# A change to a kernel

A Trainium2 kernel in raw Bass. Each change is traced through the code before it is run; then its result is given, and at the end why.

## The inputs

From the reference program:

~~~python
D_MODEL = 1024
BATCH = 1
SEQ = 512
DEPTH = 2
DEC_BATCH = 8
DEC_SEQ = 1
PAST_LEN = 2048
PAGE_SIZE = 128
N_EVEN = (DEPTH + 1) // 2
N_ODD = DEPTH // 2
MIX_WIDTH = D_MODEL
CONV_CH = MIX_WIDTH // 2
CONV_WIDTH = 31
NSA_HEADS = 8
NSA_KV_HEADS = 2
NSA_GROUP = NSA_HEADS // NSA_KV_HEADS
NSA_HD = (MIX_WIDTH - CONV_CH) // NSA_HEADS
CMP_BLOCK = 32
SEL_BLOCK = 64
SEL_RATIO = SEL_BLOCK // CMP_BLOCK
TOP_N = 16
WINDOW = 512
Q_BLOCK = 128
FORCE_SCORE = 1.0e4
NUM_BUCKETS = 32
MAX_DISTANCE = 1024
MLSTM_HEADS = 4
MLSTM_DK = D_MODEL // MLSTM_HEADS
MLSTM_DV = D_MODEL // MLSTM_HEADS
MLSTM_CHUNK = 64
MEM_TOKENS = 256
X_HEADS = 4
X_HD = D_MODEL // X_HEADS
D_FF = 2816
N_EXPERTS = 8
TOP_K = 2
D_FF_EXPERT = D_FF // TOP_K
RMS_EPS = 1e-6
LN_EPS = 1e-5
NEG = -1e30
IN_EVEN = 2 * CONV_CH + NSA_HEADS * NSA_HD + 6 * NSA_KV_HEADS * NSA_HD + 3 * NSA_HEADS
IN_ODD = 2 * MLSTM_HEADS * MLSTM_DK + 2 * MLSTM_HEADS * MLSTM_DV + 2 * MLSTM_HEADS
~~~

The reference program's inputs, by name, type and shape:

~~~text
x_prompt: float32 [1, 512, 1024]
x_sample: float32 [8, 1, 1024]
mem_prompt: float32 [1, 256, 1024]
cache_conv: float32 [1, 8, 30, 512]
cache_nsa_pages: float32 [1, 160, 128, 4, 2, 64]
cache_nsa_window: float32 [1, 8, 512, 2, 2, 64]
state_mlstm_c: float32 [1, 8, 4, 256, 256]
state_mlstm_n: float32 [1, 8, 4, 256]
state_mlstm_m: float32 [1, 8, 4]
cache_mem_kv: float32 [2, 8, 256, 2, 4, 256]
page_table: int32 [8, 16]
rel_bias: float32 [32, 8]
norm_mix: float32 [2, 1024]
norm_xattn: float32 [2, 1024]
norm_mem: float32 [2, 1024]
norm_ffn: float32 [2, 1024]
norm_final: float32 [1024]
w_in_even: float32 [1, 1024, 2328]
w_out_even: float32 [1, 1024, 1024]
conv_w: float32 [1, 31, 512]
conv_b: float32 [1, 512]
conv_ln_g: float32 [1, 512]
conv_ln_b: float32 [1, 512]
nsa_cmp_pe: float32 [1, 2, 32, 64]
nsa_cmp_w: float32 [1, 2, 32, 64, 64]
w_in_odd: float32 [1, 1024, 4104]
mlstm_b_i: float32 [1, 4]
mlstm_b_f: float32 [1, 4]
mlstm_norm: float32 [1, 1024]
w_out_odd: float32 [1, 1024, 1024]
xattn_wq: float32 [2, 1024, 1024]
xattn_wkv: float32 [2, 1024, 2048]
xattn_wo: float32 [2, 1024, 1024]
ffn_w_gu: float32 [1, 1024, 5632]
ffn_w_dn: float32 [1, 2816, 1024]
router_w: float32 [1, 1024, 8]
router_b: float32 [1, 8]
expert_w_gu: float32 [1, 8, 1024, 2816]
expert_w_dn: float32 [1, 8, 1408, 1024]
~~~

## The kernel

This version passes the check below. Parts that the changes do not touch are left out, as marked.

~~~python
import math
from contextlib import ExitStack
import numpy as np
import concourse.bass as bass
from concourse import mybir
F32 = mybir.dt.float32
BF16 = mybir.dt.bfloat16
F16 = mybir.dt.float16
I32 = mybir.dt.int32
U32 = mybir.dt.uint32
ALU = mybir.AluOpType
ACT = mybir.ActivationFunctionType
AX = mybir.AxisListType.X
P = 128
D = 1024
DC = D // P
S = 512
NB = 8
T = S + NB
HT = T // 2
# ... lines 21 to 23 left out
PAST = 2048
PAGE = 128
PAGES = PAST // PAGE
CMP = 32
CONV_W = 31
CONV_C = 4
GLP = CONV_W - 1 + S
GLW = GLP + NB * CONV_W
# ... lines 32 to 35 left out
SLOTS = 2
SLOT = 4096
UNITS = 2
TB = 104
TBN = T // TB
VEC = {}
# ... lines 42 to 45 left out
    VEC[_n] = _at
    _at += _w
VECW = _at
# ... lines 49 to 82 left out
def body(nc, I, O, ctx):
    def sb(name, shape, dt=F32):
        return ctx.enter_context(nc.sbuf_tensor(name, shape, dt))
    sems = {}
    def sem(name):
        if name not in sems:
            sems[name] = ctx.enter_context(nc.semaphore(name))
        return sems[name]
    X = sb("residual", [P, DC, T])
# ... lines 92 to 96 left out
    vec = sb("vectors", [P, VECW])
# ... lines 98 to 108 left out
    pages = sb("page_table", [1, NB * PAGES], I32)
    small = sb("small", [P, 256])
    eps = sb("eps", [P, 2])
    sq = sb("squares", [P, 2, T])
# ... lines 113 to 128 left out
    def parts_at(lo, kc, n=T):
        return at(lo, kc * n).bitcast(BF16).rearrange("p (t k n) -> p t k n", t=2, k=kc)
    def slot_view(s, *shape, rows=P):
        n = int(np.prod(shape))
        v = ring[0:rows, s, 0:n]
        if len(shape) == 2:
            v = v.rearrange("p (a b) -> p a b", a=shape[0])
        if len(shape) == 3:
            v = v.rearrange("p (a b c) -> p a b c", a=shape[0], b=shape[1])
        return v
    GL = at(0, CONV_C, GLW)
# ... lines 140 to 145 left out
    CA = at(22224, CONV_C, T)
# ... lines 147 to 161 left out
    SPT = at(10416, 16, 64)
# ... lines 163 to 194 left out
    CMB = at(15760, TBN, 8)
# ... lines 196 to 222 left out
    def counter():
        counts = {}
        def add(name, n=1):
# ... lines 226 to 234 left out
    stream, parted = [], []
    def weights(tag, src, chunks, kc, per):
        for c in range(0, chunks, per):
            n = min(per, chunks - c)
            parted.append(len(stream))
            stream.append((tag, [(lambda s, n=n: slot_view(s, n, kc * P),
                                  src[c:c + n].rearrange("c p n -> p c n"), None)]))
    def plan():
        weights("in_even", I["w_in_even"][0:16], 16, DC, 4)
        for v in range(2):
            stream.append(("cmp_w", [(lambda s: slot_view(s, CMP, P), I["cmp_w"][:, v], None)]))
        weights("in_even", I["w_in_even"][16:19], 3, DC, 4)
        for b in range(NB):
            parted.append(len(stream))
            stream.append(("cmp", [(lambda s, g=g: slot_view(s, PAGES, 2 * P)[:, g, :], None, (b * PAGES + g, 0, 256))
                                   for g in range(PAGES)]))
        stream.append(("win", [(lambda s: slot_view(s, NB, S), I["win_k"].rearrange("b p n -> p b n"), None)]))
# ... lines 252 to 261 stand in the diff
                weights("in_odd_g", I["w_in_odd"][0:1], 1, DC, 1)
                for h in range(NH):
                    weights("in_odd", I["w_in_odd"][1 + 8 * h:9 + 8 * h], 8, DC, 4)
# ... lines 265 to 267 left out
            for kv in range(2):
                for b in range(0, NB, 2):
                    stream.append(("memkv", [(lambda s: slot_view(s, 2, 2048),
# ... lines 271 to 281 left out
    for n in range(len(stream)):
        if n not in ahead:
            order.append(n)
        if n in parted and n + 1 < len(stream) and n + 1 not in parted:
            later = [m for m in parted if m > n]
            order += later[:1]
            ahead.update(later[:1])
    weight_tags = {stream[n][0] for n in parted}
    stream = [stream[n] for n in order]
# ... lines 291 to 306 stand in the diff
                   (relx, I["relx"]), (rb, I["router_b"]), (gate_b, I["gate_b"])]
    STEPS = QB * 8
    def step(i):
        return i // 8, i // 4 % 2, i // 2 % 2, i % 2
    block = ctx.enter_context(nc.Block())
    def col(name, c=0, rows=P):
        return vec[0:rows, VEC[name] + c:VEC[name] + c + 1]
# ... lines 314 to 318 left out
    def _(sp):
        sp.dma_start(pages[:, :], I["page_table"]).then_inc(sem("pages_in"), 16)
        sp.wait_ge(sem("pages_in"), 16)
        for n, (tag, moves) in enumerate(stream):
# ... lines 323 to 329 stand in the diff
                    src = I["pages"][bass.ds(number, 1), :, lo:lo + w].rearrange("a p n -> p (a n)")
                sp.dma_start(dst(s), src).then_inc(sem(f"slot_ready{s}"), 16)
    @block.gpsimd
    def _(pool):
        due = counter()
        stores = [0]
        def load(dst, src, name):
            pool.dma_start(dst, src).then_inc(sem(name), 16)
        def store(dst, src):
            stores[0] += 16
            pool.dma_start(dst, src).then_inc(sem("stored"), 16)
# ... lines 341 to 343 left out
        for dst, src in const_loads:
            load(dst[:, :], src, "consts_in")
# ... lines 346 to 348 left out
        for c in range(CONV_C):
            load(GL[:, c, GLP:GLW].rearrange("p (b w) -> p b w", b=NB)[:, :, 0:CONV_W - 1], I["cache_conv"][:, c], "conv_in")
        load(TOH, I["c_toep"], "toep_in")
        pool.wait_ge(sem("glu_done"), due("glu_done", CONV_C))
        store(O["conv_p"], GL[:, :, S:GLP])
        for c in range(CONV_C):
            store(O["conv_s"][:, c], GL[:, c, GLP:GLW].rearrange("p (b w) -> p b w", b=NB)[:, :, 1:CONV_W])
# ... lines 356 to 358 left out
        store(O["win_v_s"][:, 0:S - 1, :], I["win_v"][:, 1:S, :])
        with nc.allow_non_contiguous_dma(reason="one new column per sample"):
# ... lines 361 to 369 left out
        pool.wait_ge(sem("attention_over"), due("attention_over"))
        load(OHP, I["c_past"], "past_in")
        pool.wait_ge(sem("gates_tok"), due("gates_tok"))
# ... lines 373 to 378 stand in the diff
            pool.wait_ge(sem("mkv_done"), due("mkv_done"))
            store(O["mem_kv"][l], MK)
            stored()
# ... lines 382 to 409 left out
    def _(pe):
        due = counter()
        take_unit = {"vector": turns(psum_v), "scalar": turns(psum_s)}
        taken, parts_used = [0], [0]
        mm = nc.tensor.matmul
        def next_slot(tag):
            n = cached[taken[0]]
            assert stream[n][0] == tag, (stream[n][0], tag)
            taken[0] += 1
            return n % SLOTS, landed[n]
        def over_features(rhs, kc, who, n=T):
            pe.wait_ge(sem(f"{who}_unit_free"), due(f"{who}_unit_free"))
            u = take_unit[who]()
            for a in range(2):
                lo, w = (a * HT, HT) if n == T else (a * n // 2, n // 2)
                for k in range(kc):
                    ins = mm(u[:, a * 512:a * 512 + w], ones[:, :], rhs[:, k, lo:lo + w], start=(k == 0), stop=(k == kc - 1))
            ins.then_inc(sem(f"{who}_unit_ready"), 1)
        def norm(n=T, kc=DC):
            pe.wait_ge(sem("vector_unit_free"), due("vector_unit_free"))
            u = take_unit["vector"]()
            w = n // 2
            for k in range(kc):
                pe.wait_ge(sem("square"), due("square"))
                for a in range(2):
                    ins = mm(u[:, a * 512:a * 512 + w], ones[:, :], sq[:, k % 2, a * w:a * w + w],
# ... lines 436 to 438 left out
            ins.then_inc(sem("vector_unit_ready"), 1)
        def project(src, chunks, kc, per, readers, n=T, cols=P, wait_chunks=None):
            w = n // 2 if n == T else n
            for c in range(chunks):
                if c % per == 0:
                    pe.wait_ge(sem("parts_ready"), due("parts_ready"))
                    wt = parts[:, parts_used[0] % 2, :, 0:per * kc * P].rearrange("p t (c k m) -> p t c k m", c=per, k=kc)
                    parts_used[0] += 1
                pe.wait_ge(sem(f"{readers[c]}_unit_free"), due(f"{readers[c]}_unit_free"))
                u = take_unit[readers[c]]()
                for a in range(n // w):
                    for k in range(kc):
                        if wait_chunks and c == 0 and a == 0:
                            pe.wait_ge(sem(wait_chunks), due(wait_chunks))
                        for i, j in ((0, 0), (0, 1), (1, 0)):
# ... lines 454 to 463 stand in the diff
        pe.wait_ge(sem("consts_in"), 16 * (len(const_loads) + 2))
        pe.wait_ge(sem("ones_set"), due("ones_set"))
# ... lines 466 to 476 left out
        pe.wait_ge(sem("vector_unit_free"), due("vector_unit_free"))
        u = take_unit["vector"]()
        compress(u, lambda v: slice(v, v + 1), lambda x, v, j: PEP[:, x, v, j:j + 1]).then_inc(sem("vector_unit_ready"), 1)
        pe.wait_ge(sem("kv_ready"), due("kv_ready"))
        pe.wait_ge(sem("vector_unit_free"), due("vector_unit_free"))
        u = take_unit["vector"]()
        compress(u, lambda v: slice(v * 16, v * 16 + 16), lambda x, v, j: KVP[:, x, v, j:S:CMP]).then_inc(sem("vector_unit_ready"), 1)
        for b in range(NB):
            pe.wait_ge(sem("parts_ready"), due("parts_ready"))
            pg = parts[:, parts_used[0] % 2, :, :].rearrange("p t (g v c j) -> p t g v c j", g=PAGES, v=2, j=CMP)
            parts_used[0] += 1
            pe.wait_ge(sem("vector_unit_free"), due("vector_unit_free"))
            u = take_unit["vector"]()
            compress(u, lambda v: slice(v * 64, v * 64 + 64), lambda x, v, j: pg[:, x, :, v, :, j]).then_inc(sem("vector_unit_ready"), 1)
            pe.wait_ge(sem("vector_unit_ready"), due("vector_unit_free", 0))
            pe.sem_inc(sem("parts_free"), 1)
# ... lines 493 to 520 left out
        pe.wait_ge(sem("vector_unit_free"), due("vector_unit_free"))
# ... lines 522 to 525 left out
        ins.then_inc(sem("vector_unit_ready"), 1)
# ... lines 527 to 529 left out
            pe.wait_ge(sem("vector_unit_free"), due("vector_unit_free"))
# ... lines 531 to 535 left out
            ins.then_inc(sem("vector_unit_ready"), 1)
# ... lines 537 to 546 left out
            pe.wait_ge(sem("vector_unit_free"), due("vector_unit_free"))
# ... lines 548 to 551 left out
            ins.then_inc(sem("vector_unit_ready"), 1)
# ... lines 553 to 573 left out
            pe.wait_ge(sem("vector_unit_free"), due("vector_unit_free"))
# ... lines 575 to 581 left out
            ins.then_inc(sem("vector_unit_ready"), 1)
# ... lines 583 to 588 left out
        pe.wait_ge(sem("vector_unit_free"), due("vector_unit_free"))
# ... lines 590 to 592 left out
        ins = mm(u[0:64, 0:64], rel64, oh[:, CMP - 1:PAST:CMP], start=False, stop=True)
        ins.then_inc(sem("vector_unit_ready"), 1)
        pe.wait_ge(sem("cmp_s"), due("cmp_s"))
        pe.wait_ge(sem("vector_unit_free"), due("vector_unit_free"))
        u = take_unit["vector"]()
        ins = mm(u[0:16, 0:64], group[:, :], SCM[:, 1, :], start=True, stop=True)
        ins.then_inc(sem("vector_unit_ready"), 1)
        s, filled = next_slot("win")
        pe.wait_ge(sem(f"slot_ready{s}"), filled)
        wk = slot_view(s, NB, S)
# ... lines 603 to 614 left out
        pe.sem_inc(sem(f"slot_free{s}"), 1)
        pe.wait_ge(sem("vector_unit_free"), due("vector_unit_free"))
        u = take_unit["vector"]()
        us = [u]
        pe.wait_ge(sem("vector_unit_free"), due("vector_unit_free"))
        u = take_unit["vector"]()
        us += [u]
        banks = [us[i // 2][0:64, (i % 2) * 512:(i % 2) * 512 + 512] for i in range(4)]
        for b in range(NB):
# ... lines 624 to 629 stand in the diff
            if b % 2:
                ins.then_inc(sem(f"slot_free{s}"), 1)
        pe.wait_ge(sem("sel_mask"), due("sel_mask"))
        for i in range(4):
            mm(banks[i], rel64, oh[:, i * 512:(i + 1) * 512], start=False, stop=False)
            ins = mm(banks[i], groupT[:, :], SELN[:, i * 8:i * 8 + 8].rearrange("p (a b) -> p a b", b=1).broadcast_to([16, 8, 64]),
                     start=False, stop=True)
            if i % 2:
                ins.then_inc(sem("vector_unit_ready"), 1)
# ... lines 639 to 641 left out
        for g in range(PAGES):
# ... lines 643 to 648 left out
            nc.tensor.transpose(u[:, g * 64:(g + 1) * 64], SW[:, g * P:(g + 1) * P], ident[0:64, 0:64])
        nc.tensor.transpose(u[:, 256:320], SCM[:, :, :].rearrange("p a b -> p (a b)"), ident[0:64, 0:64])
        for v in range(2):
# ... lines 652 to 663 stand in the diff
                mm(o[:, r], wv[:, b, g, :], WPT[:, g, r], start=(g == 0), stop=False)
# ... lines 665 to 684 stand in the diff
            norm(MEM)
            project(MH, 16, DC, 4, ["scalar"] * 16, n=MEM, wait_chunks="normed")
# ... lines 687 to 697 left out
                pe.wait_ge(sem("vector_unit_free"), due("vector_unit_free"))
# ... lines 699 to 703 left out
                ins.then_inc(sem("vector_unit_ready"), 1)
# ... lines 705 to 716 left out
                pe.wait_ge(sem("vector_unit_free"), due("vector_unit_free"))
# ... lines 718 to 723 left out
                ins.then_inc(sem("vector_unit_ready"), 1)
            pe.wait_ge(sem("qxp_ready"), due("qxp_ready"))
            pe.wait_ge(sem("vector_unit_free"), due("vector_unit_free"))
            u = take_unit["vector"]()
            for b in range(NB):
                if b % 2 == 0:
                    s, filled = next_slot("memkv")
                    pe.wait_ge(sem(f"slot_ready{s}"), filled)
# ... lines 732 to 735 left out
                if b == NB - 1:
                    ins.then_inc(sem("vector_unit_ready"), 1)
                    pe.wait_ge(sem("vector_unit_ready"), due("vector_unit_free", 0))
                    pe.sem_inc(sem(f"slot_free{s}"), 1)
                elif b % 2:
                    ins.then_inc(sem(f"slot_free{s}"), 1)
            pe.wait_ge(sem("xs_probs"), due("xs_probs"))
            pe.wait_ge(sem("vector_unit_free"), due("vector_unit_free"))
# ... lines 744 to 746 left out
            ins.then_inc(sem("vector_unit_ready"), 1)
            pe.wait_ge(sem("xs_T"), due("xs_T"))
            pe.wait_ge(sem("vector_unit_free"), due("vector_unit_free"))
            u = take_unit["vector"]()
            for b in range(NB):
                if b % 2 == 0:
                    s, filled = next_slot("memkv")
                    pe.wait_ge(sem(f"slot_ready{s}"), filled)
# ... lines 755 to 759 left out
                if b == NB - 1:
                    ins.then_inc(sem("vector_unit_ready"), 1)
                    pe.wait_ge(sem("vector_unit_ready"), due("vector_unit_free", 0))
                    pe.sem_inc(sem(f"slot_free{s}"), 1)
                elif b % 2:
                    ins.then_inc(sem(f"slot_free{s}"), 1)
# ... lines 766 to 790 left out
            pe.wait_ge(sem("vector_unit_free"), due("vector_unit_free"))
# ... lines 792 to 795 left out
            ins.then_inc(sem("vector_unit_ready"), 1)
            for sb_ in range(QB):
                pe.wait_ge(sem("vector_unit_free"), due("vector_unit_free"))
# ... lines 799 to 802 left out
                ins.then_inc(sem("vector_unit_ready"), 1)
            pe.wait_ge(sem("st_ready"), due("st_ready"))
            for part in range(3):
                pe.wait_ge(sem("vector_unit_free"), due("vector_unit_free"))
# ... lines 807 to 810 left out
                ins.then_inc(sem("vector_unit_ready"), 1)
            pe.wait_ge(sem("vector_unit_free"), due("vector_unit_free"))
            u = take_unit["vector"]()
            ins = mm(u[:, 0:S], pick[:, h, :], FM[0:4, 5, 0:S], start=True, stop=True)
            ins.then_inc(sem("vector_unit_ready"), 1)
# ... lines 816 to 827 left out
                    pe.wait_ge(sem("vector_unit_free"), due("vector_unit_free"))
# ... lines 829 to 833 left out
                    ins.then_inc(sem("vector_unit_ready"), 1)
            pe.wait_ge(sem("nq_ready"), due("nq_ready"))
            pe.wait_ge(sem("vector_unit_free"), due("vector_unit_free"))
# ... lines 837 to 839 left out
            ins.then_inc(sem("vector_unit_ready"), 1)
# ... lines 841 to 847 left out
        pe.wait_ge(sem("vector_unit_free"), due("vector_unit_free"))
# ... lines 849 to 852 left out
        ins.then_inc(sem("vector_unit_ready"), 1)
        pe.wait_ge(sem("comb_ready"), due("comb_ready"))
        for e in range(NE):
            pe.wait_ge(sem("scalar_unit_free"), due("scalar_unit_free"))
            u = take_unit["scalar"]()
            for t in range(TBN):
                lo = t * TB if t < 3 else 512 + (t - 3) * TB
                ins = mm(u[:, lo:lo + TB], CMB[0:TB, t, e:e + 1].broadcast_to([TB, P]), ident[0:TB, 0:TB], start=True, stop=True)
# ... lines 861 to 867 left out
    def _(act):
        due, sent = counter(), counter()
        next_unit = turns(psum_s)
        act.sem_inc(sem("scalar_unit_free"), UNITS)
        sent("scalar_unit_free", UNITS)
# ... lines 873 to 883 stand in the diff
            for k in range(kc):
                if k >= 2:
                    act.wait_ge(sem("square_used"), due("square_used"))
                A(sq[:, k % 2, 0:n], src[:, k, 0:n], ACT.Square).then_inc(sem("square"), 1)
                act.wait_ge(sem("square"), sent("square"))
            act.wait_ge(sem("square_used"), due("square_used"))
        def norm(src, dst=H, n=T, tmp=None):
            squares(src, n)
# ... lines 892 to 894 left out
            if dst is not None:
                for k in range(DC):
                    act.wait_ge(sem("scaled"), due("scaled"))
                    from_ = sq[:, k % 2, 0:n] if tmp is None else tmp[:, k, 0:n]
                    A(dst[:, 0, k, 0:n], from_, ACT.Copy).then_inc(sem("high"), 1)
# ... lines 900 to 904 left out
        for c in range(CONV_C):
# ... lines 906 to 915 left out
            A(split(sq[:, c % 2, :]), halves(u), ACT.Sigmoid).then_inc(sem("scalar_unit_free"), 1)
# ... lines 917 to 927 left out
        act.wait_ge(sem("pages_in"), 16)
# ... lines 929 to 960 left out
        squares(CA, kc=CONV_C)
# ... lines 962 to 964 left out
        for c in range(CONV_C):
            act.wait_ge(sem("conv_normed"), due("conv_normed"))
            A(sq[:, c % 2, :], CA[:, c, :], ACT.Sigmoid).then_inc(sem("conv_gate"), 1)
# ... lines 968 to 1026 left out
        A(SPT.rearrange("p a b -> p (a b)"), u[:, :], ACT.Copy).then_inc(sem("scalar_unit_free"), 1)
# ... lines 1028 to 1085 left out
        def gate(chunks):
            for c in range(chunks):
# ... lines 1088 to 1091 left out
                A(split(sq[:, c % 2, :]), halves(u), ACT.Silu).then_inc(sem("scalar_unit_free"), 1)
# ... lines 1093 to 1121 left out
        for h in range(NH):
            if h:
                act.wait_ge(sem("head_over"), due("head_over"))
            for i, dst in enumerate((HQ, HK, HV, HO)):
                for c in range(2):
# ... lines 1127 to 1129 left out
                    A(split(dst[:, c, :]), halves(u), fn, scale=sc_).then_inc(sem("scalar_unit_free"), 1)
# ... lines 1131 to 1133 left out
            for dst in (KTOK, VTK):
                act.wait_ge(sem("scalar_unit_ready"), due("scalar_unit_ready"))
                u = next_unit()
                A(dst.rearrange("p a b -> p (a b)"), u[:, :], ACT.Copy).then_inc(sem("scalar_unit_free"), 1)
# ... lines 1138 to 1169 left out
            A(sq[:, 0, :], HH[:, 0, :], ACT.Square).then_inc(sem("scalar_steps"), 1)
            act.wait_ge(sem("scalar_steps"), sent("scalar_steps"))
            A(sq[:, 1, :], HH[:, 1, :], ACT.Square).then_inc(sem("head_out"), 1)
# ... lines 1173 to 1194 left out
    def _(dve):
        due, sent = counter(), counter()
        next_unit = turns(psum_v)
        dve.sem_inc(sem("vector_unit_free"), UNITS)
        sent("vector_unit_free", UNITS)
        V = nc.vector
        splits = [0]
        def split_weights():
# ... lines 1203 to 1208 left out
            dve.wait_ge(sem(f"slot_ready{s}"), landed[parted[m]])
            if m >= 2:
                dve.wait_ge(sem("parts_free"), m - 1)
            V.tensor_scalar(high, ring[:, s, 0:n], 65504.0, -65504.0, ALU.min, ALU.max).then_inc(sem("vector_steps"), 1)
            dve.wait_ge(sem("vector_steps"), sent("vector_steps"))
            V.tensor_tensor(low, ring[:, s, 0:n], high, ALU.subtract).then_inc(sem("parts_ready"), 1)
            dve.wait_ge(sem("parts_ready"), sent("parts_ready"))
            dve.sem_inc(sem(f"slot_free{s}"), 1)
        def split_into(high, low, value):
            V.tensor_scalar(high, value, 65504.0, -65504.0, ALU.min, ALU.max).then_inc(sem("vector_steps"), 1)
            dve.wait_ge(sem("vector_steps"), sent("vector_steps"))
            V.tensor_tensor(low, value, high, ALU.subtract).then_inc(sem("vector_steps"), 1)
            dve.wait_ge(sem("vector_steps"), sent("vector_steps"))
        def split_compression(v):
            n = [m for m in direct if stream[m][0] == "cmp_w"][v]
            s = n % SLOTS
            dve.wait_ge(sem(f"slot_ready{s}"), landed[n])
            split_into(CW[:, v, 0].bitcast(F16), CW[:, v, 1], slot_view(s, CMP, P))
            dve.sem_inc(sem(f"slot_free{s}"), 1)
        def in_parts(dst, k, value):
            V.tensor_copy(dst[:, 0, k], value).then_inc(sem("vector_steps"), 1)
            dve.wait_ge(sem("vector_steps"), sent("vector_steps"))
            V.tensor_tensor(dst[:, 1, k].bitcast(F16), value, dst[:, 0, k], ALU.subtract).then_inc(sem("vector_steps"), 1)
            dve.wait_ge(sem("vector_steps"), sent("vector_steps"))
        def post(name):
            dve.sem_inc(sem(name), 1)
        def norm(src, dst, gain, n=T, bias=1e-6, tmp=None):
            dve.wait_ge(sem("vector_unit_ready"), due("vector_unit_ready"))
            u = next_unit()
            w = n // 2
            V.tensor_scalar(inv[:, 0:n].rearrange("p (a b) -> p a b", a=2),
                                    u[:, :].rearrange("p (a b) -> p a b", a=2)[:, :, 0:w], 1.0 / D, bias, ALU.mult, ALU.add).then_inc(sem("vector_unit_free"), 1)
            dve.wait_ge(sem("vector_unit_free"), sent("vector_unit_free"))
            dve.sem_inc(sem("mean_copied"), 1)
            dve.wait_ge(sem("root"), due("root"))
            V.reciprocal(inv[:, 0:n], inv[:, 0:n]).then_inc(sem("vector_steps"), 1)
            dve.wait_ge(sem("vector_steps"), sent("vector_steps"))
            def scaled(k):
                return sq[:, k % 2, 0:n] if tmp is None else tmp[:, k, 0:n]
            for k in range(DC + 1):
                if k < DC:
                    V.scalar_tensor_tensor(scaled(k), src[:, k, 0:n], col(gain, k), inv[:, 0:n], ALU.mult, ALU.mult).then_inc(sem("vector_steps"), 1)
                    dve.wait_ge(sem("vector_steps"), sent("vector_steps"))
                    dve.sem_inc(sem("scaled"), 1)
                if k:
                    dve.wait_ge(sem("high"), due("high"))
                    V.tensor_tensor(dst[:, 1, k - 1, 0:n].bitcast(F16), scaled(k - 1), dst[:, 0, k - 1, 0:n], ALU.subtract).then_inc(sem("normed"), 1)
                    dve.wait_ge(sem("normed"), sent("normed"))
        def add_residual(per=4):
            for c in range(DC):
                dve.wait_ge(sem("vector_unit_ready"), due("vector_unit_ready"))
                u = next_unit()
                V.tensor_tensor(split(X[:, c, :]), split(X[:, c, :]), halves(u), ALU.add).then_inc(sem("vector_unit_free"), 1)
                dve.wait_ge(sem("vector_unit_free"), sent("vector_unit_free"))
                if c % per == 0:
# ... lines 1264 to 1281 stand in the diff
        dve.wait_ge(sem("x_in"), 16)
        dve.wait_ge(sem("consts_in"), 16 * (len(const_loads) + 2))
        split_weights()
        norm(X, H, "mix0")
        dve.wait_ge(sem("conv_in"), 16 * CONV_C)
        V.memset(GL[:, :, 0:CONV_W - 1], 0.0).then_inc(sem("vector_steps"), 1)
        dve.wait_ge(sem("vector_steps"), sent("vector_steps"))
        for c in range(CONV_C):
            dve.wait_ge(sem("glu_parts"), due("glu_parts"))
            V.tensor_tensor(GL[:, c, CONV_W - 1:GLP], CA[:, c, 0:S], sq[:, c % 2, 0:S], ALU.mult).then_inc(sem("vector_steps"), 1)
            dve.wait_ge(sem("vector_steps"), sent("vector_steps"))
            ext = GL[:, c, GLP:GLW].rearrange("p (b w) -> p b w", b=NB)
            V.tensor_tensor(ext[:, :, CONV_W - 1], CA[:, c, S:T], sq[:, c % 2, S:T], ALU.mult).then_inc(sem("glu_done"), 1)
# ... lines 1295 to 1320 left out
        for v in range(2):
            ins = V.tensor_scalar(KC[:, v, S:S + 16], u[:, v * 16:v * 16 + 16], PEB[:, v:v + 1], None, ALU.add)
# ... lines 1323 to 1325 left out
            else:
                ins.then_inc(sem("vector_unit_free"), 1)
                dve.wait_ge(sem("vector_unit_free"), sent("vector_unit_free"))
# ... lines 1329 to 1334 stand in the diff
                ins = V.tensor_scalar(KC[:, v, b * 64:(b + 1) * 64], u[:, v * 64:v * 64 + 64], PEB[:, v:v + 1], None, ALU.add)
                if v == 0:
                    ins.then_inc(sem("vector_steps"), 1)
# ... lines 1338 to 1347 left out
        for c in range(CONV_C):
            V.tensor_tensor(CA[:, c, :], CA[:, c, :], inv[:, :], ALU.subtract).then_inc(sem("vector_steps"), 1)
# ... lines 1350 to 1353 left out
        V.tensor_scalar(split(inv[:, :]), halves(u), 1.0 / 512, 1e-5, ALU.mult, ALU.add).then_inc(sem("vector_unit_free"), 1)
# ... lines 1355 to 1359 left out
        for c in range(CONV_C):
            V.scalar_tensor_tensor(CA[:, c, :], CA[:, c, :], col("ln_g", c), inv[:, :], ALU.mult, ALU.mult).then_inc(sem("vector_steps"), 1)
            dve.wait_ge(sem("vector_steps"), sent("vector_steps"))
            V.tensor_scalar(CA[:, c, :], CA[:, c, :], col("ln_b", c), None, ALU.add).then_inc(sem("vector_steps"), 1)
# ... lines 1364 to 1366 left out
            V.tensor_tensor(CA[:, c, :], CA[:, c, :], sq[:, c % 2, :], ALU.mult).then_inc(sem("vector_steps"), 1)
# ... lines 1368 to 1371 left out
        def shift_compressed(qb):
# ... lines 1373 to 1384 left out
            V.tensor_reduce(small[:, 32:40], CP[:, :, 0:wc], AX, ALU.max).then_inc(sem("vector_steps"), 1)
            dve.wait_ge(sem("vector_steps"), sent("vector_steps"))
            V.tensor_tensor(CP[:, :, 0:wc], CP[:, :, 0:wc], small[:, 32:40].rearrange("p (a b) -> p a b", b=1).broadcast_to([P, 8, wc]), ALU.subtract).then_inc(sem("cmp_shifted"), 1)
            dve.wait_ge(sem("cmp_shifted"), sent("cmp_shifted"))
        def norm_compressed(qb):
            wc = 4 * (qb + 1)
            dve.wait_ge(sem("cmp_exp"), due("cmp_exp"))
            V.tensor_reduce(small[:, 40:48], CP[:, :, 0:wc], AX, ALU.add).then_inc(sem("vector_steps"), 1)
# ... lines 1393 to 1401 left out
            V.tensor_tensor(CP[:, :, 0:wc], CP[:, :, 0:wc], small[:, 40:48].rearrange("p (a b) -> p a b", b=1).broadcast_to([P, 8, wc]), ALU.mult).then_inc(sem("cmp_probs"), 1)
            dve.wait_ge(sem("cmp_probs"), sent("cmp_probs"))
        def shift_scores(i):
# ... lines 1405 to 1409 left out
            V.tensor_tensor(SC[:, i % 3, :, 0:w], s3, E[:, h:h + 2, off:off + w], ALU.add).then_inc(sem("vector_unit_free"), 1)
            dve.wait_ge(sem("vector_unit_free"), sent("vector_unit_free"))
            V.tensor_reduce(small[:, m:m + 2], SC[:, i % 3, :, 0:w], AX, ALU.max, negate=True).then_inc(sem("shifted"), 1)
# ... lines 1413 to 1429 left out
        for i in range(STEPS):
# ... lines 1431 to 1440 left out
            dst = CA[64 * k:64 * k + 64, 2 * gp:2 * gp + 2, qb * P:(qb + 1) * P]
            got = u[64 * k:64 * k + 64, 0:256].rearrange("p (a b) -> p a b", a=2)
            if br == 0:
                V.tensor_copy(dst, got).then_inc(sem("vector_unit_free"), 1)
                dve.wait_ge(sem("vector_unit_free"), sent("vector_unit_free"))
            else:
                V.tensor_tensor(dst, dst, got, ALU.add).then_inc(sem("vector_unit_free"), 1)
# ... lines 1448 to 1458 left out
        V.tensor_reduce(small[0:64, 78:79], u[0:64, 0:64], AX, ALU.max).then_inc(sem("vector_steps"), 1)
# ... lines 1460 to 1476 left out
        V.tensor_tensor(SCORE[:, 0, 0:32], SCORE[:, 2, 0:32], u[0:16, 1:64:2], ALU.add).then_inc(sem("vector_unit_free"), 1)
# ... lines 1478 to 1496 left out
        V.tensor_reduce(small[0:64, 82:83], SW, AX, ALU.max, negate=True).then_inc(sem("vector_steps"), 1)
# ... lines 1498 to 1511 left out
        V.tensor_reduce(small[0:64, 84:85], SS, AX, ALU.max, negate=True).then_inc(sem("vector_steps"), 1)
# ... lines 1513 to 1525 left out
        for k in range(2):
            dst = CA[64 * k:64 * k + 64, :, S:T].rearrange("p g b -> p b g")
            got = [u[64 * k:64 * k + 64, lo:lo + 64].rearrange("p (b k g) -> p b k g", k=2, g=4)[:, :, k, :] for lo in (0, 512)]
            V.tensor_copy(dst, got[0]).then_inc(sem("vector_steps"), 1)
# ... lines 1530 to 1541 left out
        def cross(l):
# ... lines 1543 to 1549 left out
            def shift_scores(qb):
# ... lines 1551 to 1555 left out
                V.tensor_reduce(small[:, m:m + 4], XP[:, qb % 2], AX, ALU.max, negate=True).then_inc(sem("xmax"), 1)
                dve.wait_ge(sem("xmax"), sent("xmax"))
            shift_scores(0)
            for qb in range(QB):
# ... lines 1560 to 1565 left out
                V.tensor_tensor(XP[:, qb % 2], XP[:, qb % 2], small[:, m:m + 4].rearrange("p (a b) -> p a b", b=1).broadcast_to([P, 4, MEM]), ALU.mult).then_inc(sem("xprobs"), 1)
# ... lines 1567 to 1587 left out
            V.tensor_reduce(small[0:32, 104:105], XS, AX, ALU.max, negate=True).then_inc(sem("vector_steps"), 1)
# ... lines 1589 to 1612 left out
        def up(chunks, dst):
            for c in range(chunks):
# ... lines 1615 to 1617 left out
                V.tensor_tensor(split(sq[:, c % 2, :]), split(sq[:, c % 2, :]), halves(u), ALU.mult).then_inc(sem("vector_unit_free"), 1)
# ... lines 1619 to 1638 left out
        V.tensor_scalar(u_, e_, 1.0, None, ALU.add).then_inc(sem("vector_steps"), 1)
        dve.wait_ge(sem("vector_steps"), sent("vector_steps"))
        dve.sem_inc(sem("gate_one"), 1)
        V.tensor_scalar(x_, u_, -1.0, None, ALU.add).then_inc(sem("vector_steps"), 1)
# ... lines 1643 to 1650 left out
        V.tensor_tensor(l_, l_, e_, ALU.add).then_inc(sem("vector_steps"), 1)
# ... lines 1652 to 1658 left out
        V.tensor_tensor_scan(l_[:, 0:S], lf[:, 0:S], x_[:, 0:S], 0.0, ALU.add, ALU.add).then_inc(sem("vector_steps"), 1)
# ... lines 1660 to 1662 left out
        V.tensor_tensor_scan(u_[:, 0:S], e_[:, 0:S], x_[:, 0:S], NEG, ALU.max, ALU.add).then_inc(sem("vector_steps"), 1)
        dve.wait_ge(sem("vector_steps"), sent("vector_steps"))
        V.tensor_tensor(l_[:, 0:S], l_[:, 0:S], u_[:, 0:S], ALU.add).then_inc(sem("vector_steps"), 1)
# ... lines 1666 to 1673 left out
        for h in range(NH):
# ... lines 1675 to 1708 left out
            V.tensor_tensor(inter, gf, ML[:, :].rearrange("p (b h) -> p b h", h=NH)[:, :, h], ALU.add).then_inc(sem("vector_steps"), 1)
# ... lines 1710 to 1740 left out
            for c in range(2):
# ... lines 1742 to 1745 left out
                V.tensor_tensor(SN[:, h, c, :], SN[:, h, c, :], PRD[:, c, :], ALU.add).then_inc(sem("vector_steps"), 1)
# ... lines 1747 to 1766 left out
            for half in range(2):
                dve.wait_ge(sem("vector_unit_ready"), due("vector_unit_ready"))
                u = next_unit()
                product = sq[:, :, :].rearrange("p a b -> p (a b)")[:, 0:1024].rearrange("p (a b) -> p a b", a=4)
                for vc in range(2):
                    lo = half * 4
# ... lines 1773 to 1779 left out
                    V.tensor_reduce(HH[:, vc, S + lo:S + lo + 4], product, AX, ALU.add).then_inc(sem("vector_steps"), 1)
# ... lines 1781 to 1802 left out
            V.tensor_scalar(split(inv[:, :]), halves(u), 1.0 / 256, 1e-6, ALU.mult, ALU.add).then_inc(sem("vector_unit_free"), 1)
# ... lines 1804 to 1808 left out
            for c in range(2):
                V.scalar_tensor_tensor(HH[:, c, :], HH[:, c, :], col("mnorm", 2 * h + c), inv[:, :], ALU.mult, ALU.mult).then_inc(sem("vector_steps"), 1)
# ... lines 1811 to 1841 left out
        V.tensor_scalar(LOG[0:TB, :, 1], LOG[0:TB, :, 0], 1.0, None, ALU.add).then_inc(sem("vector_steps"), 1)
# ... lines 1843 to 1847 left out
        for t in range(TBN):
            for i in range(2):
                dst = CMB[0:TB, t, :] if i == 0 else TOP8[0:TB, t, :]
                V.tensor_scalar(dst, experts_iota[0:TB, :], IDXF[0:TB, t, i:i + 1], LOG[0:TB, t, 1 + i:2 + i], ALU.is_equal, ALU.mult).then_inc(sem("vector_steps"), 1)
                dve.wait_ge(sem("vector_steps"), sent("vector_steps"))
            V.tensor_tensor(CMB[0:TB, t, :], CMB[0:TB, t, :], TOP8[0:TB, t, :], ALU.add).then_inc(sem("vector_steps"), 1)
# ... lines 1854 to 1856 left out
        for e in range(NE):
            up(EXP_C, HIDE)
            for c in range(DC):
# ... lines 1860 to 1863 left out
                V.tensor_tensor(X[:, c, :], X[:, c, :], YT, ALU.add).then_inc(sem("vector_steps"), 1)
# ... lines 1865 to 1870 left out
        V.tensor_scalar(split(inv[:, :]), halves(u), 1.0 / D, 1e-6, ALU.mult, ALU.add).then_inc(sem("vector_unit_free"), 1)
# ... lines 1872 to 1876 left out
        for k in range(DC):
            V.scalar_tensor_tensor(X[:, k, :], X[:, k, :], col("final", k), inv[:, :], ALU.mult, ALU.mult).then_inc(sem("vector_steps"), 1)
# ... lines 1879 to 1885 left out
def kernel(**inputs):
# ... lines 1887 to 1900 left out
    vec = np.zeros((P, VECW), np.float32)
# ... lines 1902 to 1997 left out
~~~

## The check

Each version is built for the chip and then run in the instruction-level simulator with its race detector on. The run must end, and the outputs must be finite and agree with the reference within bounds. A version can fail by a data race, a semaphore race, a deadlock, NaN or inf, wrong values, a read of memory that it has not written, or a refusal by the build. The simulator fills memory that was never written with NaN and refuses most reads of bytes that still belong to an earlier tile.

## Change 1, to the kernel above

~~~diff
--- before.py
+++ after.py
@@ -252,10 +252,10 @@
         for b in range(0, NB, 2):
             stream.append(("ksel", [(lambda s, b2=b2, g=g: slot_view(s, 2, PAGES, P)[:, b2, g, :], None,
                                      ((b + b2) * PAGES + g, 256, 128)) for b2 in range(2) for g in range(PAGES)]))
-        stream.append(("win", [(lambda s: slot_view(s, NB * 4, P), I["win_v"].rearrange("b (g p) n -> p (b g) n", p=P), None)]))
         for b in range(0, NB, 2):
             stream.append(("vsel", [(lambda s, b2=b2, g=g: slot_view(s, 2, PAGES, P)[:, b2, g, :], None,
                                      ((b + b2) * PAGES + g, 384, 128)) for b2 in range(2) for g in range(PAGES)]))
+        stream.append(("win", [(lambda s: slot_view(s, NB * 4, P), I["win_v"].rearrange("b (g p) n -> p (b g) n", p=P), None)]))
         weights("out_even", I["w_out_even"], DC, DC, 4)
         for l in range(2):
             if l == 1:
@@ -291,16 +291,21 @@
     parted = [n for n, item in enumerate(stream) if item[0] in weight_tags]
     direct = [n for n, item in enumerate(stream) if item[0] not in weight_tags]
     cached = [n for n in direct if stream[n][0] != "cmp_w"]
-    shared = [n for n, item in enumerate(stream) if item[0] in ("cmp", "vsel")]
-    shared += [n for n in direct if stream[n][0] == "ksel"][1:]
-    shared.sort()
+    queues = [1] * len(stream)
+    for n, (tag, _) in enumerate(stream):
+        if tag in ("cmp", "ksel", "vsel"):
+            queues[n] = 2 if tag == "cmp" else 3
+    queues[cached[1]] = 1
+    shared_scalar = [n for n in range(len(stream)) if queues[n] > 1]
+    shared_pool = [n for n in range(len(stream)) if queues[n] > 2]
+    POOL_SHARE = 16 * len(stream[shared_pool[0]][1][2::3])
     words = []
     for n in parted:
         src = stream[n][1][0][1]
         words.append(PAGES * 2 * P if src is None else src.shape[1] * src.shape[2])
     landed, total = [], [0] * SLOTS
     for n, (_, moves) in enumerate(stream):
-        total[n % SLOTS] += 16 * len(moves)
+        total[n % SLOTS] += 16 * (len(moves) - len(moves[2::queues[n]] if queues[n] > 2 else ()))
         landed.append(total[n % SLOTS])
     const_loads = [(ident, I["c_ident"]), (vec, I["vectors"]), (group, I["c_group"]), (groupT, I["c_groupT"]),
                    (own, I["c_own"]), (rowok, I["c_row"]), (tri, I["c_tri"]), (experts_iota, I["c_expert"]),
@@ -323,7 +328,7 @@
             s = n % SLOTS
             if n >= SLOTS:
                 sp.wait_ge(sem(f"slot_free{s}"), n // SLOTS)
-            for dst, src, page in (moves[::2] if n in shared else moves):
+            for dst, src, page in moves[::queues[n]]:
                 if page is not None:
                     entry, lo, w = page
                     number = sp.value_load(pages[0:1, entry:entry + 1], min_val=0, max_val=I["pages"].shape[0] - 1)
@@ -373,6 +378,13 @@
         store(gates_dram.rearrange("(b n) -> b n", b=NB), small[0:NB, 0:24])
         stored()
         load(SG[:, 0:3], gates_dram.rearrange("(r n) -> r n", n=3), "gates_rows")
+        pool.wait_ge(sem("pages_in"), 16)
+        for n in shared_pool:
+            s = n % SLOTS
+            pool.wait_ge(sem(f"slot_free{s}"), n // SLOTS)
+            for dst, _, (entry, lo, w) in stream[n][1][2::queues[n]]:
+                number = pool.value_load(pages[0:1, entry:entry + 1], min_val=0, max_val=I["pages"].shape[0] - 1)
+                pool.dma_start(dst(s), I["pages"][bass.ds(number, 1), :, lo:lo + w].rearrange("a p n -> p (a n)")).then_inc(sem("pages_pool"), 16)
         for l in range(2):
             pool.wait_ge(sem("mixer_over"), due("mixer_over"))
             load(MX, I["memT"], "mem_in")
@@ -454,10 +466,10 @@
                             weight, x = wt[:, i, c % per, k, 0:cols], src[:, j, k, a * w:a * w + w]
                             ins = mm(u[0:cols, a * 512:a * 512 + w], weight if i else weight.bitcast(F16), x.bitcast(F16) if j else x,
                                      start=(k == 0 and i + j == 0), stop=(k == kc - 1 and i == 1))
+                    if a == 0 and c % per == 0 and c:
+                        pe.wait_ge(sem(f"{readers[c - 1]}_unit_ready"), before)
+                        pe.sem_inc(sem("parts_free"), 1)
                 ins.then_inc(sem(f"{readers[c]}_unit_ready"), 1)
-                if c % per == 0 and c:
-                    pe.wait_ge(sem(f"{readers[c - 1]}_unit_ready"), before)
-                    pe.sem_inc(sem("parts_free"), 1)
                 before = due(f"{readers[c]}_unit_free", 0)
             pe.wait_ge(sem(f"{readers[c]}_unit_ready"), before)
             pe.sem_inc(sem("parts_free"), 1)
@@ -624,6 +636,8 @@
             if b % 2 == 0:
                 s, filled = next_slot("ksel")
                 pe.wait_ge(sem(f"slot_ready{s}"), filled)
+                if b:
+                    pe.wait_ge(sem("pages_pool"), due("pages_pool", POOL_SHARE))
                 ks = slot_view(s, 2, PAGES * P)
             for i in range(4):
                 ins = mm(banks[i], QP[:, b, :], ks[:, b % 2, i * 512:(i + 1) * 512], start=(b == 0), stop=False)
@@ -652,12 +666,22 @@
             ins = nc.tensor.transpose(u[0:8, 320 + 64 * v:384 + 64 * v], NEWP[:, v, :], ident[0:64, 0:64])
         ins.then_inc(sem("scalar_unit_ready"), 1)
         pe.wait_ge(sem("sample_T"), due("sample_T"))
+        pe.wait_ge(sem("vector_unit_free"), due("vector_unit_free"))
+        u = take_unit["vector"]()
+        o = u
+        for b in range(NB):
+            if b % 2 == 0:
+                s, filled = next_slot("vsel")
+                pe.wait_ge(sem(f"slot_ready{s}"), filled)
+                pe.wait_ge(sem("pages_pool"), due("pages_pool", POOL_SHARE))
+                vs = slot_view(s, 2, PAGES, P)
+            for g in range(PAGES):
+                ins = mm(o[:, 512 + 8 * b:520 + 8 * b], vs[:, b % 2, g, :], SPT[:, g, 8 * b:8 * b + 8], start=(g == 0), stop=(g == PAGES - 1))
+            if b % 2:
+                ins.then_inc(sem(f"slot_free{s}"), 1)
         s, filled = next_slot("win")
         pe.wait_ge(sem(f"slot_ready{s}"), filled)
         wv = slot_view(s, NB, 4, P)
-        pe.wait_ge(sem("vector_unit_free"), due("vector_unit_free"))
-        u = take_unit["vector"]()
-        o = u
         for b in range(NB):
             r = slice(8 * b, 8 * b + 8)
             for g in range(4):
@@ -665,20 +689,9 @@
             for v in range(2):
                 mm(o[:, r], NEWV[:, v, :], NEWT[:, v, r], start=False, stop=False)
             ins = mm(o[:, r], VCS[:, b // 2, :], CPT2[:, r], start=False, stop=True)
-        ins.then_inc(sem(f"slot_free{s}"), 1)
-        for b in range(NB):
-            if b % 2 == 0:
-                s, filled = next_slot("vsel")
-                pe.wait_ge(sem(f"slot_ready{s}"), filled)
-                vs = slot_view(s, 2, PAGES, P)
-            for g in range(PAGES):
-                ins = mm(o[:, 512 + 8 * b:520 + 8 * b], vs[:, b % 2, g, :], SPT[:, g, 8 * b:8 * b + 8], start=(g == 0), stop=(g == PAGES - 1))
-            if b == NB - 1:
-                ins.then_inc(sem("vector_unit_ready"), 1)
-                pe.wait_ge(sem("vector_unit_ready"), due("vector_unit_free", 0))
-                pe.sem_inc(sem(f"slot_free{s}"), 1)
-            elif b % 2:
-                ins.then_inc(sem(f"slot_free{s}"), 1)
+        ins.then_inc(sem("vector_unit_ready"), 1)
+        pe.wait_ge(sem("vector_unit_ready"), due("vector_unit_free", 0))
+        pe.sem_inc(sem(f"slot_free{s}"), 1)
         pe.wait_ge(sem("mix_ready"), due("mix_ready"))
         project(H, DC, DC, 4, ["vector"] * DC)
         def cross(l):
@@ -873,11 +886,11 @@
         A = nc.scalar.activation
         loaded = [0]
         def load_pages():
-            n = shared[loaded[0]]
+            n = shared_scalar[loaded[0]]
             loaded[0] += 1
             s = n % SLOTS
             act.wait_ge(sem(f"slot_free{s}"), n // SLOTS)
-            for dst, _, (entry, lo, w) in stream[n][1][1::2]:
+            for dst, _, (entry, lo, w) in stream[n][1][1::queues[n]]:
                 number = act.value_load(pages[0:1, entry:entry + 1], min_val=0, max_val=I["pages"].shape[0] - 1)
                 act.dma_start(dst(s), I["pages"][bass.ds(number, 1), :, lo:lo + w].rearrange("a p n -> p (a n)")).then_inc(sem(f"slot_ready{s}"), 16)
         def squares(src, n=T, kc=DC):
@@ -1264,18 +1277,24 @@
                     split_weights()
             dve.sem_inc(sem("residual"), 1)
         def convolve(c, first, end):
+            for j in range(first, end):
+                wj, dst, src = col("conv_w", c * CONV_W + j), CA[:, c, 0:S], GL[:, c, j:j + S]
+                if j == 0:
+                    V.tensor_scalar(dst, src, wj, col("conv_b", c), ALU.mult, ALU.add).then_inc(sem("vector_steps"), 1)
+                    dve.wait_ge(sem("vector_steps"), sent("vector_steps"))
+                else:
+                    V.scalar_tensor_tensor(dst, src, wj, dst, ALU.mult, ALU.add).then_inc(sem("vector_steps"), 1)
+                    dve.wait_ge(sem("vector_steps"), sent("vector_steps"))
+        def convolve_samples(c):
             ext = GL[:, c, GLP:GLW].rearrange("p (b w) -> p b w", b=NB)
-            for j in range(first, end):
-                wj = col("conv_w", c * CONV_W + j)
-                for dst, src in ((CA[:, c, 0:S], GL[:, c, j:j + S]), (CA[:, c, S:T], ext[:, :, j])):
-                    if j > first:
-                        dve.wait_ge(sem("vector_steps"), sent("vector_steps", 0) - 1)
-                    if j == 0:
-                        V.tensor_scalar(dst, src, wj, col("conv_b", c), ALU.mult, ALU.add).then_inc(sem("vector_steps"), 1)
-                    else:
-                        V.scalar_tensor_tensor(dst, src, wj, dst, ALU.mult, ALU.add).then_inc(sem("vector_steps"), 1)
-                    sent("vector_steps")
-            dve.wait_ge(sem("vector_steps"), sent("vector_steps", 0))
+            product = sq[:, 0, 0:NB * CONV_W].rearrange("p (b w) -> p b w", b=NB)
+            taps = vec[:, VEC["conv_w"] + c * CONV_W:VEC["conv_w"] + (c + 1) * CONV_W].rearrange("p (a w) -> p a w", a=1)
+            V.tensor_tensor(product, ext, taps.broadcast_to([P, NB, CONV_W]), ALU.mult).then_inc(sem("vector_steps"), 1)
+            dve.wait_ge(sem("vector_steps"), sent("vector_steps"))
+            V.tensor_reduce(CA[:, c, S:T], product, AX, ALU.add).then_inc(sem("vector_steps"), 1)
+            dve.wait_ge(sem("vector_steps"), sent("vector_steps"))
+            V.tensor_scalar(CA[:, c, S:T], CA[:, c, S:T], col("conv_b", c), None, ALU.add).then_inc(sem("vector_steps"), 1)
+            dve.wait_ge(sem("vector_steps"), sent("vector_steps"))
         V.memset(ones[:, :], 1.0).then_inc(sem("vector_steps"), 1)
         dve.wait_ge(sem("vector_steps"), sent("vector_steps"))
         dve.sem_inc(sem("ones_set"), 1)
@@ -1329,6 +1348,8 @@
         for b in range(NB):
             split_weights()
             convolve(b // 2, (b % 2) * 16, CONV_W if b % 2 else 16)
+            if b % 2:
+                convolve_samples(b // 2)
             dve.wait_ge(sem("vector_unit_ready"), due("vector_unit_ready"))
             u = next_unit()
             for v in range(2):
~~~

### Trace

1. The diff, hunk by hunk.
 - Stream plan: the second `"win"` item (win_v) moves behind the four `"vsel"` items.
 - Queue tables: `shared` becomes `queues`, `shared_scalar`, `shared_pool`, `POOL_SHARE`; `landed` drops the Pool's share.
 - SP loop: takes `moves[::queues[n]]`.
 - Pool: new page loads into `ring`, with waits on `pages_in` and `slot_free{s}` and increments of `pages_pool`.
 - PE `project`: the `parts_free` post moves between the two halves of a chunk.
 - PE ksel and vsel: waits on `pages_pool`; vsel runs before win_v; the `vector_unit_ready` increment moves to the end.
 - ACT `load_pages`: uses `shared_scalar` and stride `queues[n]`.
 - DVE: `convolve` covers prompt columns only; new `convolve_samples` uses `sq[:, 0, 0:248]`, `ext`, `vec`, `CA[:, c, S:T]`.

2. Stream positions. The reorder loop pulls the next parted item ahead at the end of each parted run. in_even takes 0..3, the pulled in_even 4, cmp_w 5 and 6, cmp 7..14, the pulled out_even 15, win_k 16, ksel 17..20, vsel 21..24, win_v 25, out_even 26. `cached` without cmp_w begins 16, 17, so `queues[cached[1]] = 1` gives ksel0 to SP alone. PE's `next_slot` calls ask for win, ksel four times, vsel four times, win; every assert holds.

3. Move counts. A ksel or vsel item has 2 × 16 = 32 moves. Stride 3 gives SP 11 (0, 3, ..., 30), ACT 11 (1, ..., 31), Pool 10 (2, ..., 29), covering 32. `landed` grows by 16 × 22 = 352 for such an item and by 512 for ksel0, and for cmp both halves still count. `POOL_SHARE` is 160. Pool items are 18, 19, 20 and 21..24, seven in all; PE waits on `pages_pool` three times (`if b:`) and four times. The totals agree at 1120.

4. Slot frees. Pool waits `slot_free{s}` ≥ `n // SLOTS`: 9 for 18 and 19, 10 for 20 and 21, up to 12 for 24. Slot 0 before 18 held 0, 2, ..., 16, nine items. Slot 1 before 19 held 1, ..., 17, nine items. win_v (25, slot 1) waits 12 frees, namely through 23. out_even at 26 waits 13, through 24. The last vsel posts its own free with `if b % 2:`, and win_v posts by `pe.sem_inc(sem(f"slot_free{s}"), 1)` after the wait for its matmuls. No free is lost.

5. Could ACT or Pool block in a cycle? ACT still makes fifteen page loads. vsel0 now needs ksel 19 freed and vsel1 needs ksel 20; earlier they needed ksel 20 and win_v. vsel2 and vsel3 need vsel0 and vsel1, as before. Each need is met no later in PE's order than the old one. Pool's next printed work is `wait_ge(sem("mixer_over"), ...)`, behind this phase. The lines that post `gates_tok`, which Pool must pass first, are left out, so that position cannot be confirmed.

6. Pool operands. `pages` is written by SP and `pool.wait_ge(sem("pages_in"), 16)` precedes the `value_load`. Destination and source shapes are those of the ACT loads, 128 partitions by 128 elements. Plain DMAs from Pool are allowed by the Trainium skill. This closes.

7. Does the single `pages_pool` semaphore show which item has landed? The Pool loop is, per item, a wait on `slot_free{s}`, ten DMAs each with `.then_inc(sem("pages_pool"), 16)`, then the next item. No wait for its own DMAs stands between items.
 - After win_k is consumed, `slot_free0` reaches 9 and Pool issues the ten DMAs of item 18 into slot 0.
 - ksel0 (17) comes from SP and is consumed without any Pool wait; its last matmul raises `slot_free1` to 9.
 - Pool may then issue the ten DMAs of item 19 into slot 1, also on `pages_pool`.
 - PE for b = 2 waits `pages_pool` ≥ 160 and reads slot 0.
 The number 160 can be made of part of 18's increments and part of 19's. Nothing makes 18's DMAs complete before 19's are issued: `slot_free1` ≥ 9 depends on ksel0 alone.

8. Does the Pool queue order these completions? The Trainium skill's "DMA: Bandwidth & Descriptors" page says that two DMAs in flight on one semaphore let a wait pass before the earlier has fully landed, and asks for one semaphore per in-flight slot. It also says two DMAs through the same engine are not ordered, and nothing orders them across the 16 engines. `slot_ready{s}` does not cover the gap, since `landed` excludes the Pool's moves. The same mixing recurs: for b = 4 the wait is 320, while item 20's DMAs may be issued once ksel1 is consumed; vsel items alternate likewise. Only the last wait, 1120, has no later increments behind it. By contrast `slot_ready0` and `slot_ready1` cannot mix, as the next load of a slot follows its consumption.

9. `project`. For c = 4, after half a = 0, PE waits `{readers[3]}_unit_ready` ≥ `before`, set after chunk 3 from `due(..., 0)`, the count of units taken. Chunk 3's last matmul has already been issued with its increment, so the wait ends. Then `parts_free` rises while chunk 4 reads the other half of `parts`. With n ≠ T there is one half and a == 0 still occurs. One post per per-group plus the final one: unchanged.

10. PE vsel and win_v. Unit `u` has two banks: vsel writes columns 512..575, win_v columns 0..63. Each eight-column group opens and closes before the next in its bank, so `start` clears bits only of finished groups. `ins.then_inc(sem("vector_unit_ready"), 1)` now sits on the last win_v matmul, after all vsel matmuls; TensorE matmuls complete in program order. `sample_T` still precedes both.

11. Convolution. b even does taps 0..15 and b odd 16..30 on `CA[:, c, 0:S]`, each step waited. Samples: `product` is [P, 8, 31], 248 ≤ 520 columns; `taps` is [P, 1, 31] broadcast; the reduction over the last axis gives [P, 8], then the bias is added. The arithmetic matches the removed tap loop. The new samples are in `ext` column 30 from the glu loop, and the cached ones were waited by `conv_in`.
 `sq[:, 0]` was last read in the printed code by DVE's own glu multiply, and the DVE waits each step. `squares(CA, ...)` on ACT needs finished CA values. ACT lines 917 to 960 are partly left out, so another use of `sq` there cannot be excluded.

12. Weighing. Slots, counts, PSUM flags and the convolution close in the printed lines. The remaining fault is `pages_pool`: the PE wait for 160, first met at b = 2 of the ksel loop, can be met by increments of item 18 or of item 19. The unordered read of slot 0 follows from that same wait. The forecast is a semaphore race, somewhat uncertain because the build or simulator might treat one Pool queue's DMAs as completing in order.

Verdict before the run: it fails with a semaphore race (chance of passing: 32 in 100).

### Result

The version failed with a semaphore race.

~~~text
SemaphoreRace: PE (I-7915) waits for semaphore $120 pages_pool >= 160, which can be met by Pool (I-3111) (incremented it to 16), Pool (I-3127) (incremented it to 32), Pool (I-3143) (incremented it to 48), Pool (I-3159) (incremented it to 64), Pool (I-3175) (incremented it to 80), Pool (I-3191) (incremented it to 96), Pool (I-3207) (incremented it to 112), Pool (I-3223) (incremented it to 128), Pool (I-3239) (incremented it to 144), Pool (I-3255) (incremented it to 160) and also by Pool (I-3159) (incremented it to 64), Pool (I-3175) (incremented it to 80), Pool (I-3191) (incremented it to 96), Pool (I-3207) (incremented it to 112), Pool (I-3223) (incremented it to 128), Pool (I-3239) (incremented it to 144), Pool (I-3255) (incremented it to 160), Pool (I-3272) (incremented it to 176), Pool (I-3288) (incremented it to 192), Pool (I-3304) (incremented it to 208): on hardware the wait may pa
~~~

## Trying a fix

Steps 7 and 8 found this fault. The PE wait for 160 counts item 18's ten increments, 16 to 160; the message's other set takes 64 to 160 plus item 19's 176 to 208, and is cut after that. One `pages_pool` semaphore per slot separates them, vsel included.

~~~diff
--- before.py
+++ after.py
@@ -385,5 +385,5 @@
             for dst, _, (entry, lo, w) in stream[n][1][2::queues[n]]:
                 number = pool.value_load(pages[0:1, entry:entry + 1], min_val=0, max_val=I["pages"].shape[0] - 1)
-                pool.dma_start(dst(s), I["pages"][bass.ds(number, 1), :, lo:lo + w].rearrange("a p n -> p (a n)")).then_inc(sem("pages_pool"), 16)
+                pool.dma_start(dst(s), I["pages"][bass.ds(number, 1), :, lo:lo + w].rearrange("a p n -> p (a n)")).then_inc(sem(f"pages_pool{s}"), 16)
         for l in range(2):
             pool.wait_ge(sem("mixer_over"), due("mixer_over"))
@@ -638,5 +638,5 @@
                 pe.wait_ge(sem(f"slot_ready{s}"), filled)
                 if b:
-                    pe.wait_ge(sem("pages_pool"), due("pages_pool", POOL_SHARE))
+                    pe.wait_ge(sem(f"pages_pool{s}"), due(f"pages_pool{s}", POOL_SHARE))
                 ks = slot_view(s, 2, PAGES * P)
             for i in range(4):
@@ -674,5 +674,5 @@
                 s, filled = next_slot("vsel")
                 pe.wait_ge(sem(f"slot_ready{s}"), filled)
-                pe.wait_ge(sem("pages_pool"), due("pages_pool", POOL_SHARE))
+                pe.wait_ge(sem(f"pages_pool{s}"), due(f"pages_pool{s}", POOL_SHARE))
                 vs = slot_view(s, 2, PAGES, P)
             for g in range(PAGES):
~~~

Slot 0 carries items 18, 20, 22, 24 and slot 1 carries 19, 21, 23, so the counts end at 640 and 480. Pool refills a slot only after `slot_free{s}` reports matmuls that follow the PE wait, so no later increment can fill a wait. One more semaphore is used. Left-out users of `sq` and the posting of `gates_tok` remain the main risk, a moderate one. Chance of passing: 83 in 100.

The patched version passed the check.

The pass confirms that per-slot counts on `pages_pool{s}` remove the race; the patched version was not run on a chip. The patch cures the fault and adds no order: Pool may still issue item 19's loads while item 18's are in flight. It costs one more semaphore and gives up no part of the change. The message's other set is not cut, as the text before the patch has it: it is complete with ten increments, seven of item 18 and three of item 19, and only the explanation behind it is cut. The risks over `sq` and `gates_tok` rested on left-out lines and did not show. The three hunks were tested only together.

## Why change 1 failed

The deciding rule is on the Trainium skill's DMA page: one semaphore per in-flight slot, not one per stream. Before the change SP and ACT counted every page load on `slot_ready{s}`, and a slot's next load waits for `slot_free{s}`, which follows the wait of the slot's consumer: PE for the ksel and vsel items, DVE for the cmp items. On a chip PE could read pages not yet landed; the page reports stale reads from such sharing on trn2. For this kernel that is not run.

The trace in hindsight. The forecast before the run was right. Step 7 decided it by finding no wait for one item's DMAs to land before the next item's are issued, and by tracing `slot_free1` to ksel0; step 8 added the skill's rule. Step 3's numbers recount: ten Pool moves, 160 per item, seven items, 1120.

Step 9 is false in "One post per per-group plus the final one": with eight chunks and `per` 4 the posts come at c = 4 and at the end, two for two groups, the final one included.

The result settles step 12's doubt: the check does not take the DMAs of one Pool queue to complete in order, and nothing orders them across engines. Step 5's `gates_tok` position and step 11's other uses of `sq` rested on left-out lines; the patched version keeps that code and passed in the simulator.

To carry over. When page loads for alternating ring slots move to another queue, check whether the next slot's DMAs are ordered after the consumer's wait for the current slot, or after the landing of all the current slot's DMAs. If they are ordered after neither, one running semaphore count cannot tell them apart: give each slot its own semaphore, or add one of those two orders.
